# A change to a kernel

A Trainium2 kernel in raw Bass. Each change is traced through the code before it is run; then its result is given, and at the end why.

## The inputs

From the reference program:

~~~python
D_MODEL = 1024
BATCH = 1
SEQ = 256
DEPTH = 2
GRID_W = 64
CTX_LEN = 256
EPS = 1e-6
F_FLOOR = 1e-20
N_MOD = 6
HG_WIDTH = 512
HG_HEADS = 4
HG_DIM = HG_WIDTH // HG_HEADS
CHUNK = 16
SC_WIDTH = 512
SC_HALF = SC_WIDTH // 2
CONV_W = 3
IN_COLS = 5 * HG_WIDTH + 3 * SC_WIDTH
SPLITS = tuple(HG_WIDTH * i for i in range(1, 6)) + (5 * HG_WIDTH + SC_WIDTH, 5 * HG_WIDTH + 2 * SC_WIDTH)
PEER_HEADS = 8
PEER_QDIM = 256
PEER_HALF = PEER_QDIM // 2
N_KEYS = 128
N_EXPERTS = N_KEYS * N_KEYS
PEER_TOPK = 16
PEER_BLOCK = 128
DEPTH_2 = 4
N_MIXERS = 3
N_META = 16
NORM_EPS = 1e-6
FOX_HEADS = 16
FOX_HEAD_DIM = D_MODEL // FOX_HEADS
FOX_Q_BLOCK = 128
FOX_IN = 4 * D_MODEL + FOX_HEADS
GLA_HEADS = 4
GLA_DK = D_MODEL // 2 // GLA_HEADS
GLA_DV = D_MODEL // GLA_HEADS
GLA_GATE_RANK = 16
GLA_GATE_NORMALIZER = 16.0
GLA_CHUNK = 64
GLA_QK = GLA_HEADS * GLA_DK
GLA_V = GLA_HEADS * GLA_DV
GLA_IN = 2 * GLA_QK + 2 * GLA_V + GLA_GATE_RANK
GDN_HEADS = 8
GDN_DK = 128
GDN_DV = 128
def setup_inputs(seed=0):
    out = dict(first_inputs(seed))
    for name, value in second_inputs(seed + 1).items():
        if name != "x":
            out[name + "_2"] = value
    return out
def setup_inputs(seed=0):
    import zlib
    import numpy as np
    out = dict(_drawn_inputs(seed))
    spreads = {}
    factors = {'ctx': 2.673,
     'c_ctx': 3.692,
     'fox_q_gain_2': 8.0,
     'fox_k_gain_2': 8.0,
     'gla_o_gain_2': 4.93,
     'gdn_o_gain_2': 7.38}
    for name, (base, spread) in spreads.items():
        noise = np.random.default_rng([zlib.crc32(name.encode()), seed]).standard_normal(out[name].shape)
        drawn = base * np.exp(spread * noise) if base else spread * noise
        out[name] = __import__('jax').numpy.asarray(drawn.astype(out[name].dtype))
    for name, factor in factors.items():
        out[name] = (out[name] * factor).astype(out[name].dtype)
    return out
~~~

## The kernel

This version passes the check below. Parts that the changes do not touch are left out, as marked.

~~~python
import numpy as np
from collections import namedtuple
from contextlib import ExitStack, contextmanager
import concourse.bass as bass
from concourse import mybir
from concourse.alu_op_type import AluOpType as ALU
F32 = mybir.dt.float32
F32R = mybir.dt.float32r
I32 = mybir.dt.int32
U32 = mybir.dt.uint32
ACT = mybir.ActivationFunctionType
AX = mybir.AxisListType.X
P = 128
D = 1024
KD = D // P
EPS = 1e-6
SEQ = 256
TWO = 2 * SEQ
DEPTH = 2
HG_HEADS = 4
GRID_W = 64
PEER_HEADS = 8
TOPK = 16
N_KEYS = 128
SEL = PEER_HEADS * TOPK
LEVELS = 7
META = 16
T2 = META + SEQ
TILES2 = ((0, 128), (128, 128), (256, 16))
FOX_HEADS = 16
DK_FOX = 64
GDN_HEADS = 8
D_FF = 2816
KF = D_FF // P
# ... lines 35 to 37 left out
NEG = -1e30
SMALL = {}
def small_columns():
    at = 0
    for name, n in (("c_ctx", KD), ("c", KD), ("b_mod", DEPTH * 48), ("norm1_g", DEPTH * KD),
                    ("norm2_g", DEPTH * KD), ("conv_w", DEPTH * 12), ("lb_logits", DEPTH * 8),
                    ("final_g", KD), ("norm_mix_2", 4 * KD), ("norm_ffn_2", 4 * KD),
                    ("fox_q_gain_2", 2), ("fox_k_gain_2", 2), ("gla_b_alpha_2", 4),
                    ("gla_o_gain_2", 2), ("gdn_conv_w_2", 96), ("gdn_o_gain_2", 1)):
        SMALL[name] = (at, n)
        at += n
    return at
N_SMALL = small_columns()
# ... lines 51 to 58 stand in the diff
N_CONST = const_columns()
def constants():
    c = np.zeros((P, N_CONST), np.float32)
    def put(name, value):
        a, n = CONST[name]
        c[:, a:a + n] = value
    i = np.arange(P)
# ... lines 66 to 72 stand in the diff
    fwd = np.zeros((P, LEVELS, P), np.float32)
    for l in range(LEVELS):
        m = 1 << l
        same = (i[:, None] // (2 * m)) == (i[None, :] // (2 * m))
        left = (i // m) % 2 == 0
        fwd[:, l] = same & left[:, None] & ~left[None, :]
        both[:, l] = same & (left[:, None] != left[None, :])
# ... lines 80 to 86 stand in the diff
    def __init__(self, nc):
        self.nc, self.stages, self.used, self.done = nc, 0, 0, 0
@contextmanager
def stage(k, name, signals):
    k.stages += 1
    sems = [k.nc.alloc_semaphore(f"{name}_{s}_{k.stages}") for s in signals.split()]
    with k.nc.Block(no_gpsimd_drain=True) as block:
        yield block, namedtuple("Signals", signals)(*sems)
    if sems:
        k.nc.clear_and_free_semaphores(sems)
    k.nc.all_engine_barrier()
def sbuf(k, es, name, shape, dtype=F32):
    k.stages += 1
    return es.enter_context(k.nc.sbuf_tensor(f"{name}_{k.stages}", shape, dtype))
# ... lines 101 to 109 left out
def plan_weights(a):
    units = []
    def chunks(w, order):
        for c in order:
            units.append((w[c], w.shape[-1]))
    for l in range(DEPTH):
        chunks(a.w_mod[l], range(48))
    for l in range(DEPTH):
        chunks(a.w_in[l], range(32))
        chunks(a.w_out[l], range(8))
        chunks(a.peer_wq[l], range(16))
    for i in range(4):
        kind, j = i % 3, i // 3
        w_in, extra, w_out = {0: (a.fox_w_in_2, a.fox_w_f, a.fox_w_out_2), 1: (a.gla_w_in_2, a.gla_w_a, a.gla_w_out_2),
                              2: (a.gdn_w_in_2, a.gdn_w_ab, a.gdn_w_out_2)}[kind]
        chunks(w_in[j], range(w_in.shape[1]))
        chunks(extra[j], range(extra.shape[1]))
# ... lines 127 to 135 left out
def load_unit(k, sp, u):
    if u < len(k.units):
        src, n = k.units[u]
        sp.dma_start(k.ring[:, u % RING, 0:n], src).then_inc(k.landed[u % RING], 16)
class Norm:
# ... lines 141 to 146 left out
        self.total = sbuf(k, es, "total", [P, T])
        self.rstd = self.total
        self.bank = k.bank[BANKS - 1][:, 0:T]
# ... lines 150 to 154 left out
    def act_root(self, act, s):
        act.wait_ge(s.sum, 1)
        act.activation(self.rstd[:, :], self.bank, ACT.Ln, scale=1.0 / D, bias=self.k.eps[:, 0:1]).then_inc(s.logged, 1)
        act.wait_ge(s.logged, 1)
        act.activation(self.rstd[:, :], self.rstd[:, :], ACT.Exp, scale=-0.5).then_inc(s.root, 1)
# ... lines 160 to 166 left out
    def pe_sum(self, pe, s):
        pe.wait_ge(s.added, KD - 1)
        pe.matmul(self.bank, self.k.ones, self.total[:, :], start=True, stop=True).then_inc(s.sum, 1)
    def dve_add(self, dve, s):
        for c in range(1, KD):
# ... lines 172 to 174 left out
            dve.tensor_tensor(self.total[:, :], self.sq[:, 0, :] if c == 1 else self.total[:, :], self.sq[:, c, :],
                              ALU.add).then_inc(s.added, 1)
# ... lines 177 to 191 left out
        def _(act):
            norm.act_squares(act, s)
            norm.act_root(act, s)
        @block.tensor
        def _(pe):
            norm.pe_sum(pe, s)
        @block.vector
        def _(dve):
            norm.dve_add(dve, s)
            for c in range(KD):
                norm.dve_scale(dve, s, c)
def project(k, name, outs, x, evict, by=None, extra="", finish=None, split_x=None, norm=None, tables=False):
# ... lines 204 to 206 left out
    before = k.done
    k.done += n_units
    KT, T = x.shape[1], x.shape[2]
# ... lines 210 to 213 left out
    with ExitStack() as es, stage(k, name, signals) as (block, s):
        if split_x is None:
            high, low = (sbuf(k, es, n, [P, KT, T], F32R) for n in ("x_high", "x_low"))
        else:
            high, low = split_x
# ... lines 219 to 226 left out
        def _(sp):
            for u in range(n_units):
                sp.wait_ge(s.w_low, u + 1)
                load_unit(k, sp, first + u + RING)
        @block.tensor
        def _(pe):
            if norm is not None:
                norm.pe_sum(pe, s)
            for u, (c, j) in enumerate(unit_of):
                n, m, t0, nt = outs[c]
                if j == 0 and c >= BANKS:
                    old = c - BANKS
                    pe.wait_ge(took[by(old)], sum(by(i) == by(old) for i in range(old + 1)))
                pe.wait_ge(s.w_low, u + 1)
                slot = u % SPLIT
                for i in range(min(KD, KT - j * KD)):
# ... lines 243 to 245 left out
                    cols = slice(i * m, i * m + P)
# ... lines 247 to 264 left out
        def _(act):
# ... lines 266 to 268 left out
            def begin(first_units):
# ... lines 270 to 274 left out
                if split_x is None:
                    for t in range(KT):
# ... lines 277 to 279 left out
                        act.copy(high[:, t, :], x[:, t, :]).then_inc(s.x_high, 1)
# ... lines 281 to 305 left out
def copy(k, eng, out, in_):
    if eng is k.nc.scalar:
        return eng.copy(out, in_)
    return eng.tensor_copy(out, in_)
# ... lines 310 to 313 left out
        def _(pe):
            for g, group in enumerate(groups):
                if g >= BANKS:
                    pe.wait_ge((s.act_took, s.dve_took)[g % 2], (g - BANKS) // 2 + 1)
                for i, (out, in_) in enumerate(group):
                    m, n = in_.shape
                    last = pe.transpose(k.bank[g % BANKS][0:n, i * P:i * P + m], in_, k.ident[0:m, 0:m])
                last.then_inc(s.turned, 1)
# ... lines 322 to 330 left out
        def _(act):
            take(act, 0, s.act_took)
        @block.vector
        def _(dve):
            take(dve, 1, s.dve_took)
def modulation(k):
    with ExitStack() as es:
        cond = sbuf(k, es, "cond", [P, KD, 2])
        parts = sbuf(k, es, "parts", [P, KD, 2, 2], F32R)
        with stage(k, "cond", "done high") as (block, s):
            @block.scalar
            def _(act):
                act.activation(cond[:, :, 0], k.small("c_ctx"), ACT.Silu)
                act.activation(cond[:, :, 1], k.small("c"), ACT.Silu).then_inc(s.done, 1)
                act.wait_ge(s.done, 1)
                act.copy(parts[:, :, 0, :], cond[:, :, :]).then_inc(s.high, 1)
            @block.vector
            def _(dve):
                dve.wait_ge(s.high, 1)
                dve.tensor_tensor(parts[:, :, 1, :], cond[:, :, :], parts[:, :, 0, :].bitcast(F32), ALU.subtract)
# ... lines 351 to 353 left out
        with stage(k, "modulate", "w_high w_low took turned added multiplied") as (block, s):
            rows = sbuf(k, es, "rows", [4, 2, 4 * P])
            w_high, w_low = (sbuf(k, es, n, [P, 2, 4, D], F32R) for n in ("w_high", "w_low"))
            fold = k.const("fold")[0:4, :]
            @block.sync
            def _(sp):
                for u in range(n_units):
                    sp.wait_ge(s.w_low, u + 1)
                    load_unit(k, sp, u + RING)
# ... lines 363 to 398 left out
            def _(dve):
                def take(g):
                    dve.wait_ge(s.turned, g + 1)
                    l, c = divmod(4 * g, 48)
                    bias = k.small("b_mod")[:, 4 * g:4 * g + 4].unsqueeze(2).broadcast_to([P, 4, 2])
# ... lines 404 to 418 left out
        total = sbuf(k, es, "total", [P, 8])
# ... lines 420 to 440 left out
        def _(act):
            load_tables(act)
            act.wait_ge(s.subs, 2)
            act.activation(e[:, :, :], e[:, :, :], ACT.Exp).then_inc(s.exps, 1)
# ... lines 445 to 450 left out
        low = sbuf(k, es, "low", [P, 2, HG_HEADS, SEQ])
        high = sbuf(k, es, "high", [P, 2, HG_HEADS, SEQ])
        @block.scalar
        def _(act):
            for d in range(2):
                act.activation(high[:, d, :, :], z[:, d * HG_HEADS:(d + 1) * HG_HEADS, :], ACT.Sigmoid).then_inc(s.sig, 1)
            for d in range(2):
                act.activation(key[:, d, :, :], z[:, d * HG_HEADS:(d + 1) * HG_HEADS, :], ACT.Sigmoid, scale=-1.0).then_inc(s.keyed, 1)
            load_tables(act)
            for d in range(2):
                act.wait_ge(s.fed, d + 1)
                act.activation(low[:, d, :, :], low[:, d, :, :], ACT.Ln).then_inc(s.logs, 1)
                act.activation(high[:, d, :, :], high[:, d, :, :], ACT.Ln).then_inc(s.logs, 1)
        @block.gpsimd
        def _(pool):
            for d in range(2):
                pool.wait_ge(s.keyed, d + 1)
                up = k.upper[:, l, d * HG_HEADS:(d + 1) * HG_HEADS].unsqueeze(2).broadcast_to([P, HG_HEADS, SEQ])
                pool.tensor_tensor(key[:, d, :, :], key[:, d, :, :], up, ALU.mult)
# ... lines 470 to 495 left out
        steps = LEVELS + 2
        shape = lambda m: [P, HG_HEADS, SEQ // (2 * m), m]
# ... lines 498 to 508 left out
        def _(pool):
            for j in range(2, steps):
                if j >= 4:
                    pool.wait_ge(s.scaled, j - 2)
                differences(pool, j).then_inc(s.apart, 1)
        @block.scalar
        def _(act):
            act.activation(gate, gate, ACT.Silu)
            load_tables(act)
            for j in range(1, steps):
                if j == 1:
                    act.wait_ge(s.first_apart, 1)
                else:
                    act.wait_ge(s.apart, j - 1)
                act.activation(dif[:, j % 3, :, :, :], dif[:, j % 3, :, :, :], ACT.Exp).then_inc(s.decayed, 1)
# ... lines 524 to 580 left out
        def _(pool):
            conv.run(pool, s)
# ... lines 583 to 634 left out
        turned = sbuf(k, es, "turned", [P, 2, 2, HG_HEADS, P])
        @block.scalar
        def _(act):
            for h in range(HG_HEADS):
                act.activation(dec[:, 0, h, :], bc[:, 0, h, :], ACT.Exp, scale=-1.0, bias=bc[:, 0, h, SEQ - 1:SEQ])
            act.activation(dec[:, 1, :, :], bc[:, 1, :, :], ACT.Exp, scale=-1.0).then_inc(s.grown, 1)
# ... lines 641 to 675 left out
        order = Order(pool, s.conv)
# ... lines 677 to 694 left out
    t0, t1 = seqs[0] * SEQ, (seqs[-1] + 1) * SEQ
# ... lines 696 to 730 left out
SLOTS = 8
# ... lines 732 to 742 left out
def peer_experts(k, a, l, tiles, qr, hT):
# ... lines 744 to 749 left out
    with ExitStack() as es, stage(k, "experts", slots + " keys scored took step chosen spread grown weights dotted "
# ... lines 751 to 754 left out
        rows = sbuf(k, es, "rows", [P, SLOTS - 2, 2 * D])
# ... lines 756 to 759 left out
        where = sbuf(k, es, "where", [P, 2, TOPK], U32)
# ... lines 761 to 763 left out
        lowest = sbuf(k, es, "lowest", [P, 4])
        total = sbuf(k, es, "total", [P, 4])
# ... lines 766 to 780 left out
        def _(sp):
            sp.dma_start(keys[:, :, :], a.peer_subkeys[l]).then_inc(s.keys, 16)
        @block.gpsimd
        def _(pool):
            for n in range(N):
                i, e = divmod(n, SEL)
                if e % TOPK == 0:
                    pool.wait_ge(s.chosen, n // TOPK + 1)
                if n >= SLOTS:
                    pool.wait_ge(s.summed, n - SLOTS + 1)
                pool.indirect_dma_start(slot(n), None, table, bass.IndirectOffsetOnAxis(ap=expert[:, i % 2, e:e + 1], axis=0)
                                        ).then_inc(landed[n % SLOTS], 16)
# ... lines 793 to 828 left out
        def _(act):
# ... lines 830 to 834 left out
            def exps(g):
                act.wait_ge(s.spread, g + 1)
                act.activation(top[:, g % 4, :], top[:, g % 4, :], ACT.Exp, bias=lowest[:, g % 4:g % 4 + 1],
                               accum_out=total[:, g % 4:g % 4 + 1]).then_inc(s.grown, 1)
# ... lines 839 to 848 left out
            for pair in range(N // 2):
# ... lines 850 to 862 left out
                act.activation(gelu[:, pair % 4, :], products[:, i % 2, e:e + 2], ACT.Gelu).then_inc(s.gelu, 1)
                if e % TOPK == 0:
                    act.wait_ge(s.weights, g + 1)
                act.wait_ge(s.gelu, pair + 1)
# ... lines 867 to 869 left out
                for j in range(2):
# ... lines 871 to 873 left out
                    act.mul(diag[:, (n + j) % 4, :], k.ident, weighed[:, pair % 4, j:j + 1]).then_inc(s.diag, 1)
# ... lines 875 to 877 left out
        def _(dve):
            full = [P, TOPK, TOPK]
            steps = 0
            def choose(g):
                nonlocal steps
                i, h = divmod(g, PEER_HEADS)
                pair = lambda ap: [ap[:, c, :] for c in range(2)]
                dve.wait_ge(s.took, 4 * i + h // 2 + 1)
                values = [scores[:, c, :] for c in (2 * h, 2 * h + 1)]
                for kind in range(2):
                    if kind == 0:
                        sets = list(zip(values, pair(best), pair(where)))
                    else:
# ... lines 891 to 893 left out
                        dve.tensor_tensor(cand[:, :, :], best[:, 0, :].unsqueeze(2).broadcast_to(full),
                                          best[:, 1, :].unsqueeze(1).broadcast_to(full), ALU.add).then_inc(s.step, 1)
# ... lines 896 to 919 left out
                dve.tensor_scalar(lowest[:, g % 4:g % 4 + 1], top[:, g % 4, 0:1], -1.0, None, ALU.mult).then_inc(s.spread, 1)
                dve.tensor_scalar(part[:, 0, :], pos[:, :], 4, None, ALU.logical_shift_right)
                dve.tensor_scalar(part[:, 1, :], pos[:, :], TOPK - 1, None, ALU.bitwise_and).then_inc(s.step, 1)
# ... lines 923 to 929 left out
                iota = k.const("iota").unsqueeze(1).broadcast_to(full)
# ... lines 931 to 949 left out
                dve.scalar_tensor_tensor(out=expert[:, i % 2, h * TOPK:(h + 1) * TOPK], in0=index[:, 0, :], scalar=float(N_KEYS),
                                         in1=index[:, 1, :], op0=ALU.mult, op1=ALU.add).then_inc(s.chosen, 1)
            def weigh(g):
# ... lines 953 to 955 left out
                dve.reciprocal(total[:, g % 4:g % 4 + 1], total[:, g % 4:g % 4 + 1]).then_inc(s.step, 1)
# ... lines 957 to 960 left out
            def add_out(i):
                t = tiles[i]
                dve.wait_ge(s.turned, i + 1)
                cols = slice(t * P, (t + 1) * P)
# ... lines 965 to 1009 left out
def turn_values(k, name, values, v):
    transpose_chunks(k, name, [(v[0:n, i, c * P:(c + 1) * P], values[:, c, t0:t0 + n])
                               for i, (t0, n) in enumerate(TILES2) for c in range(KD)])
def head_norms(k, name, sets, ones, width, mean=True, gated=None):
    chunks = [(x, c) for x, _ in sets for c in range(KD)]
    with ExitStack() as es, stage(k, name, "squares summed logged root normed") as (block, s):
        sq = sbuf(k, es, "sq", [P, len(chunks), T2])
        rstd = sbuf(k, es, "rstd", [P, len(chunks), T2])
        @block.scalar
        def _(act):
            load_tables(act)
            for n, (x, c) in enumerate(chunks):
                act.activation(sq[:, n, :], x[:, c, :], ACT.Square).then_inc(s.squares, 1)
            for n in range(len(chunks)):
                act.wait_ge(s.summed, n + 1)
                act.activation(rstd[:, n, :], k.bank[n % BANKS][:, 0:T2], ACT.Ln, scale=1.0 / width if mean else 1.0,
                               bias=k.eps[:, 0:1]).then_inc(s.logged, 1)
            for n in range(0, len(chunks), 2):
                act.wait_ge(s.logged, n + 2)
                act.activation(rstd[:, n:n + 2, :], rstd[:, n:n + 2, :], ACT.Exp, scale=-0.5).then_inc(s.root, 1)
        @block.tensor
        def _(pe):
            for n in range(len(chunks)):
                pe.wait_ge(s.squares, n + 1)
                if n >= BANKS:
                    pe.wait_ge(s.logged, n - BANKS + 1)
                pe.matmul(k.bank[n % BANKS][:, 0:T2], ones, sq[:, n, :], start=True, stop=True).then_inc(s.summed, 1)
        @block.vector
        def _(dve):
            for n in range(0, len(chunks), 2):
                dve.wait_ge(s.root, n // 2 + 1)
                x, c = chunks[n]
                dve.scalar_tensor_tensor(out=x[:, c:c + 2, :], in0=x[:, c:c + 2, :], scalar=sets[n // KD][1], in1=rstd[:, n:n + 2, :],
                                         op0=ALU.mult, op1=ALU.mult).then_inc(s.normed, 1)
            if gated is not None:
                out, gate = gated
                dve.wait_ge(s.normed, len(chunks) // 2)
                dve.tensor_tensor(out, sets[0][0], gate, ALU.mult)
def fox(k, a, j, norm):
    H = k.H
    with ExitStack() as es:
        q = sbuf(k, es, "q", [P, KD, T2])
# ... lines 1052 to 1058 stand in the diff
                if c == 32:
                    return copy(k, eng, f[:, 0, :], bank[0:FOX_HEADS, 0:T2])
                return copy(k, eng, (q, kk, values, gate)[c // 8][:, c % 8, :], bank[:, 0:T2])
            project(k, "fox_in", [(1, P, 0, T2)] * 32 + [(1, FOX_HEADS, 0, T2)], H[:, :, 0:T2], evict, norm=norm)
            turn_values(k, "fox_values", values, v)
        gq, gk = k.small("fox_q_gain_2")[:, j:j + 1], k.small("fox_k_gain_2")[:, j:j + 1]
        with ExitStack() as es2, stage(k, "fox_gates", "order absd expd lned") as (block, s):
            tmp = sbuf(k, es2, "tmp", [FOX_HEADS, T2])
# ... lines 1067 to 1079 stand in the diff
                act.wait_ge(s.absd, 1)
                act.activation(tmp[:, :], tmp[:, :], ACT.Exp, scale=-1.0).then_inc(s.expd, 1)
                act.wait_ge(s.expd, 1)
                act.activation(tmp[:, :], tmp[:, :], ACT.Ln, bias=k.one[0:FOX_HEADS, 0:1]).then_inc(s.lned, 1)
                act.activation(gate[:, :, :], gate[:, :, :], ACT.Sigmoid)
        head_norms(k, "qk_norms", [(q[:, :, :], k.qgain[:, 0:1]), (kk[:, :, :], gk)], k.ones64, DK_FOX)
        fox_attention(k, q, kk, v, gate, f)
# ... lines 1087 to 1217 stand in the diff
    NH = 4
    with ExitStack() as es:
        q = sbuf(k, es, "q", [P, NH, T2])
        kk = sbuf(k, es, "k", [P, NH, T2])
        v = sbuf(k, es, "v", [P, 3, D])
        r = sbuf(k, es, "r", [P, KD, T2])
        low = sbuf(k, es, "low", [16, T2])
# ... lines 1225 to 1228 left out
        with ExitStack() as inner:
            values = sbuf(k, inner, "values", [P, KD, T2])
            def evict(eng, c, bank, s):
                if c == 24:
                    return copy(k, eng, low[:, :], bank[0:16, 0:T2])
                if c >= NH:
                    out = kk[:, c - NH, :] if c < 8 else values[:, c - 8, :] if c < 16 else r[:, c - 16, :]
                    return copy(k, eng, out, bank[:, 0:T2])
                if eng is k.nc.scalar:
# ... lines 1238 to 1241 left out
        with ExitStack() as es2, stage(k, "gla_gates", "made order ready expd lned") as (block, s):
# ... lines 1243 to 1245 left out
            def _(pool):
                pool.memset(att[:, :, :, :], 0.0)
            @block.tensor
            def _(pe):
                for h in range(NH):
                    last = pe.matmul(k.bank[h][:, 0:T2], alpha[:, h * P:(h + 1) * P], low[:, :], start=True, stop=True)
                last.then_inc(s.made, 1)
            @block.vector
            def _(dve):
                order = Order(dve, s.order)
                bias = k.small("gla_b_alpha_2")
# ... lines 1257 to 1270 left out
            def _(act):
                load_tables(act)
                act.wait_ge(s.ready, 1)
                act.activation(tmp[:, :, :], tmp[:, :, :], ACT.Exp, scale=-1.0).then_inc(s.expd, 1)
                act.wait_ge(s.expd, 1)
                act.activation(tmp[:, :, :], tmp[:, :, :], ACT.Ln, bias=k.one[:, 0:1]).then_inc(s.lned, 1)
        gla_attention(k, q, kk, b, att, r)
        with ExitStack() as es2, stage(k, "gla_mix", "mixed dve_took squares summed logged root") as (block, s):
# ... lines 1279 to 1281 left out
            def _(pe):
                for c in range(KD):
# ... lines 1284 to 1287 left out
                    last.then_inc(s.mixed, 1)
# ... lines 1289 to 1295 left out
            def _(act):
                for c in range(KD):
                    act.wait_ge(s.mixed, c + 1)
# ... lines 1299 to 1304 left out
                act.activation(rstd[:, :, :], rstd[:, :, :], ACT.Exp, scale=-0.5).then_inc(s.root, 1)
# ... lines 1306 to 1317 left out
def gla_attention(k, q, kk, b, att, gate):
    NH = 4
    whole, full_tiles = T2, 2 * P
    steps = [("diag", 0)] + [("level", l) for l in range(LEVELS)] + [("cross", 0), ("cross", 1)]
    with ExitStack() as es, stage(k, "gla_attend", "apart decayed scaled scored took order") as (block, s):
# ... lines 1323 to 1334 left out
        def blocks(j):
            kind, l = steps[j]
# ... lines 1337 to 1343 left out
        def _(pool):
            for j in range(1, len(steps)):
                view, middle, near, far = spans(*steps[j])
                if j >= 3:
                    pool.wait_ge(s.scaled, j - 1)
                out = dif[:, j % 2, :, :]
                pool.tensor_tensor(view(out, 0), middle(b[:, :, :]).broadcast_to(near), view(b[:, :, :], 0), ALU.subtract)
                pool.tensor_tensor(view(out, 1), view(b[:, :, :], 1), middle(b[:, :, :]).broadcast_to(far), ALU.subtract).then_inc(s.apart, 1)
# ... lines 1352 to 1363 left out
        def _(dve):
            order = Order(dve, s.order)
            def factors(j):
                if j >= 2:
                    dve.wait_ge(s.scored, j - 1)
# ... lines 1369 to 1378 left out
            def take(j):
                kind, l = steps[j]
                dve.wait_ge(s.scored, j + 1)
                for n, (i, t0, t1, m) in enumerate(blocks(j)):
                    data = banks(j)[n][0:m, :].rearrange("p (h t) -> p h t", h=NH)[:, :, 0:t1 - t0]
                    out = att[0:m, i, :, t0:t1]
                    if kind == "level":
                        mask = k.fwd[0:m, l, 0:t1 - t0].bitcast(I32).unsqueeze(1).broadcast_to([m, NH, t1 - t0])
# ... lines 1387 to 1391 left out
            def take_diag():
                dve.wait_ge(s.scored, 1)
                for n, (i, t0, t1, m) in enumerate(blocks(0)):
                    data = banks(0)[n][0:m, :].rearrange("p (h t) -> p h t", h=NH)[:, :, 0:t1 - t0]
                    mask = k.both[0:m, LEVELS, 0:t1 - t0].unsqueeze(1).broadcast_to([m, NH, t1 - t0])
# ... lines 1397 to 1418 left out
def gdn(k, a, norm):
    H = k.H
    NH = GDN_HEADS
    with ExitStack() as es:
        qkv = sbuf(k, es, "qkv", [P, 24, T2])
        gate = sbuf(k, es, "gate", [P, NH, T2])
        rows = sbuf(k, es, "rows", [NH, 6, T2])
        o = sbuf(k, es, "o", [P, NH, T2])
        with ExitStack() as es1:
# ... lines 1428 to 1441 left out
            def evict(eng, c, bank, s):
# ... lines 1443 to 1445 left out
                if eng is k.nc.scalar and 3 <= j <= 14:
                    eng.wait_ge(s.convolved, j - 2)
                    pair = qkv[:, 2 * j - 6:2 * j - 4, :]
# ... lines 1449 to 1471 left out
            def _(act):
                load_tables(act)
                act.activation(ea[:, :], k.gdn_ab[:, 0:1], ACT.Exp)
                act.wait_ge(s.ready, 1)
                act.activation(tmp[:, :], tmp[:, :], ACT.Exp, scale=-1.0).then_inc(s.expd, 1)
                act.wait_ge(s.expd, 1)
                act.activation(tmp[:, :], tmp[:, :], ACT.Ln, bias=k.one[0:NH, 0:1]).then_inc(s.lned, 1)
                act.activation(rows[:, 1, :], rows[:, 1, :], ACT.Sigmoid)
                act.activation(gate[:, :, :], gate[:, :, :], ACT.Silu)
# ... lines 1481 to 1486 left out
def gdn_tile(k, i, qkv, rows, state, o):
    NH = GDN_HEADS
    t0, n = TILES2[i]
    levels = LEVELS if n == P else 4
    cols = slice(t0, t0 + n)
    q, kk, v = (qkv[:, c * NH:(c + 1) * NH, cols] for c in range(3))
    G = 2
    with ExitStack() as es:
# ... lines 1495 to 1506 left out
        with ExitStack() as es1, stage(k, "gdn_a", "spread grown apart faded order made products turned") as (block, s):
# ... lines 1508 to 1514 left out
            def _(pe):
                for h in range(NH):
                    pick = k.ident[0:NH, h:h + 1]
                    at = slice((h % 4) * P, (h % 4) * P + n)
# ... lines 1519 to 1525 left out
                for h in range(NH):
                    at = slice((h % 4) * P, (h % 4) * P + n)
# ... lines 1528 to 1531 left out
                for h in range(NH):
                    at = slice((h % 4) * P, (h % 4 + 1) * P)
# ... lines 1534 to 1593 left out
            def _(pool):
                for j, (l, g) in enumerate(steps):
                    if j >= G:
                        pool.wait_ge(s.lower, j - G + 1)
                        if l == 1:
                            pool.wait_ge(s.took, j - G + 1)
                    mask = k.fwd[0:n, l, 0:n].unsqueeze(1).broadcast_to([n, 4, n])
                    pool.tensor_tensor(grp(UM, g), grp(U, g), mask, ALU.mult).then_inc(s.masked, 1)
# ... lines 1602 to 1627 left out
            def _(act):
                for j, (l, g) in enumerate(steps[G:], G):
                    act.wait_ge(s.lower, j + 1)
                    if j >= 2 * G:
                        act.wait_ge(s.twice, j - 2 * G + 1)
                    act.copy(grp(Z, g), bank4(g, n)[:, :, 0:n]).then_inc(s.copied, 1)
# ... lines 1634 to 1700 left out
        high, low = (sbuf(k, es, n, [P, KF, T2], F32R) for n in ("hidden_high", "hidden_low"))
        gate = sbuf(k, es, "gate", [P, 2, T2])
        hidden = sbuf(k, es, "hidden", [P, 2, T2])
        def make_high(act, j, s):
            act.wait_ge(s.dve_took, j + 1)
            act.copy(high[:, j, :], hidden[:, j % 2, :]).then_inc(s.high, 1)
        def make_low(dve, j, s):
            dve.wait_ge(s.high, j + 1)
            dve.tensor_tensor(low[:, j, :], hidden[:, j % 2, :], high[:, j, :].bitcast(F32), ALU.subtract).then_inc(s.low, 1)
# ... lines 1710 to 1731 left out
        def _(sp):
            sp.dma_start(k.Y[:, :, 0:META], a.meta).then_inc(s.loaded, 16)
            sp.wait_ge(s.loaded, 16)
# ... lines 1735 to 1741 left out
        before = norm("norm_mix_2", i)
# ... lines 1743 to 1749 left out
        both = sbuf(k, es, "both", [P, LEVELS + 1, P], I32)
# ... lines 1751 to 1761 left out
        k.qgain = sbuf(k, es, "qgain", [P, 1])
        k.eps = sbuf(k, es, "eps", [P, 1])
        k.one = sbuf(k, es, "one", [P, 1])
        k.bank = [es.enter_context(nc.psum_tensor(f"bank{i}", [P, 512], F32)) for i in range(BANKS)]
        k.small = lambda name: k.small_sb[:, SMALL[name][0]:SMALL[name][0] + SMALL[name][1]]
        k.const = lambda name: k.const_sb[:, CONST[name][0]:CONST[name][0] + CONST[name][1]]
        k.ident, k.ones, k.ones64, k.causal = (k.const(n) for n in ("ident", "ones", "ones64", "causal"))
        k.fwd = k.const("fwd").rearrange("p (l n) -> p l n", l=LEVELS)
        k.both = both
# ... lines 1771 to 1776 left out
            def _(sp):
                for dst, src in ((k.small_sb[:, :], a.small), (k.const_sb[:, :], a.const), (both[:, :, :], a.both),
                                 (k.fox_b[:, :], a.fox_b), (k.gdn_ab[:, :], a.gdn_ab), (k.alpha[:, :], a.gla_w_alpha2_2[0]), (k.X[:, :, :], a.tokens)):
                    sp.dma_start(dst, src).then_inc(s.loaded, 16)
                for u in range(RING):
                    load_unit(k, sp, u)
                sp.wait_ge(s.loaded, 16 * 7)
            @block.vector
            def _(dve):
                dve.memset(k.eps[:, :], EPS)
                dve.memset(k.one[:, :], 1.0)
# ... lines 1788 to 1798 left out
        def _(sp):
            sp.dma_start(out, src).then_inc(k.stored, 16)
            sp.wait_ge(k.stored, 16)
def features(v):
    return np.asarray(v).reshape(-1, P).T
def weights(w, cols=None):
# ... lines 1805 to 1819 left out
    for name, (at, n) in SMALL.items():
# ... lines 1821 to 1823 left out
    const, both = constants()
# ... lines 1825 to 1857 left out
~~~

## The check

Each version is built for the chip and then run in the instruction-level simulator with its race detector on. The run must end, and the outputs must be finite and agree with the reference within bounds. A version can fail by a data race, a semaphore race, a deadlock, NaN or inf, wrong values, a read of memory that it has not written, or a refusal by the build. The simulator fills memory that was never written with NaN and refuses most reads of bytes that still belong to an earlier tile.

## Change 1, to the kernel above

~~~diff
--- before.py
+++ after.py
@@ -51,8 +51,8 @@
 CONST = {}
 def const_columns():
     at = 0
-    for name, n in (("ident", P), ("ones", P), ("ones64", P), ("causal", 3 * P), ("decay_incl", P),
-                    ("decay_strict", P), ("fwd", LEVELS * P), ("iota", TOPK), ("pick", FOX_HEADS), ("fold", 2)):
+    for name, n in (("ident", P), ("ones", P), ("ones64", P), ("causal", 3 * P), ("causal_last", T2), ("pick2", FOX_HEADS), ("decay_incl", P),
+                    ("decay_strict", P), ("fwd", LEVELS * P), ("iota", TOPK), ("fold", 2)):
         CONST[name] = (at, n)
         at += n
     return at
@@ -66,7 +66,9 @@
     put("ident", np.eye(P))
     put("ones", 1.0)
     put("ones64", (i[:, None] // 64) == (i[None, :] // 64))
-    put("causal", np.concatenate([np.zeros((P, 2 * P)), np.where(i[None, :] > i[:, None], NEG, 0.0)], 1))
+    put("causal", np.concatenate([np.zeros((P, 2 * P)), np.where(i[None, :] > i[:, None], -NEG, 0.0)], 1))
+    put("causal_last", np.where(np.arange(T2)[None, :] > 2 * P + (i % 32)[:, None], -NEG, 0.0))
+    put("pick2", sum((i[:, None] == np.arange(FOX_HEADS)[None, :] + r) for r in (0, 32)))
     put("decay_incl", np.where(i[:, None] > i[None, :], NEG, 0.0))
     put("decay_strict", np.where(i[:, None] < i[None, :], 1.0, 0.0))
     both = np.zeros((P, LEVELS + 1, P), np.int32)
@@ -80,7 +82,6 @@
     both[:, LEVELS] = np.eye(P)
     put("fwd", fwd.reshape(P, -1))
     put("iota", np.arange(TOPK)[None, :])
-    put("pick", sum((i[:, None] == np.arange(FOX_HEADS)[None, :] + r) for r in (0, 64)))
     put("fold", (i[:, None] % 2) == np.arange(2)[None, :])
     return c, both.reshape(P, -1)
 class Program:
@@ -1052,7 +1053,7 @@
         kk = sbuf(k, es, "k", [P, KD, T2])
         v = sbuf(k, es, "v", [P, 3, D])
         gate = sbuf(k, es, "gate", [P, KD, T2])
-        f = sbuf(k, es, "f", [FOX_HEADS, 3, T2])
+        f = sbuf(k, es, "f", [FOX_HEADS, 2, T2])
         with ExitStack() as inner:
             values = sbuf(k, inner, "values", [P, KD, T2])
             def evict(eng, c, bank, s):
@@ -1067,13 +1068,12 @@
             @block.vector
             def _(dve):
                 order = Order(dve, s.order)
-                order(dve.tensor_scalar(k.qgain[:, 0:1], gq, DK_FOX ** -0.5, None, ALU.mult))
+                order(dve.tensor_scalar(k.qgain[:, 0:1], gq, -(DK_FOX ** -0.5), None, ALU.mult))
                 order(dve.tensor_scalar(f[:, 0, :], f[:, 0, :], k.fox_b[:, j:j + 1], None, ALU.add))
                 dve.scalar_tensor_tensor(out=tmp[:, :], in0=f[:, 0, :], scalar=-1.0, in1=f[:, 0, :], op0=ALU.mult, op1=ALU.max).then_inc(s.absd, 1)
                 dve.wait_ge(s.lned, 1)
                 order(dve.scalar_tensor_tensor(out=f[:, 0, :], in0=f[:, 0, :], scalar=0.0, in1=tmp[:, :], op0=ALU.min, op1=ALU.subtract))
                 order(dve.tensor_tensor_scan(f[:, 1, :], k.ones[0:FOX_HEADS, 0:1].broadcast_to([FOX_HEADS, T2]), f[:, 0, :], 0.0, ALU.mult, ALU.add))
-                order(dve.tensor_scalar(f[:, 2, :], f[:, 1, :], -1.0, None, ALU.mult))
             @block.scalar
             def _(act):
                 load_tables(act)
@@ -1087,131 +1087,188 @@
     project_residual_2(k, "fox_out", H[:, :, 0:T2])
 def fox_attention(k, q, kk, v, gate, f):
     H = k.H
-    steps = [(h, i) for h in range(FOX_HEADS) for i in range(3)]
+    steps = []
+    for g in range(4):
+        steps += [("last", g)] + [("head", 4 * g + j) for j in range(4)]
     NS = len(steps)
-    with ExitStack() as es, stage(k, "attention", "rows picked scored maxed negated exped rcp normed turned copied mixed gated") as (block, s):
-        sc = sbuf(k, es, "sc", [P, 3, T2])
-        pr = sbuf(k, es, "pr", [P, 3, T2])
-        pT = sbuf(k, es, "pT", [P, 2, 3, T2])
-        mx = sbuf(k, es, "mx", [P, 3])
-        nmx = sbuf(k, es, "nmx", [P, 3])
-        total = sbuf(k, es, "total", [P, 3])
-        inv = sbuf(k, es, "inv", [P, 3])
-        rows_q = sbuf(k, es, "rows_q", [80, T2])
-        rows_k = sbuf(k, es, "rows_k", [80, T2])
-        picked = sbuf(k, es, "picked", [80, 2, T2])
-        @block.sync
-        def _(sp):
-            sp.wait_ge(s.rows, 2)
-            sp.dma_start(rows_q[0:FOX_HEADS, :], f[:, 1, :]).then_inc(s.rows, 16)
-            sp.dma_start(rows_k[64:80, :], f[:, 2, :]).then_inc(s.rows, 16)
+    heads_to = [sum(kind == "head" for kind, _ in steps[:n + 1]) for n in range(NS)]
+    lasts_to = [sum(kind == "last" for kind, _ in steps[:n + 1]) for n in range(NS)]
+    with ExitStack() as es, stage(k, "attention", "cleared ends_high ends_low high low rows scored lowest exped rcp normed turned copied mixed gated") as (block, s):
+        q_high, q_low = (sbuf(k, es, n, [P, KD, 2 * P], F32R) for n in ("q_high", "q_low"))
+        end_high, end_low = (sbuf(k, es, n, [P, KD, P], F32R) for n in ("end_high", "end_low"))
+        k_high, k_low = (sbuf(k, es, n, [P, KD, T2], F32R) for n in ("k_high", "k_low"))
+        c_rows = sbuf(k, es, "c_rows", [48, T2], F32R)
+        pick = sbuf(k, es, "pick", [48, FOX_HEADS], F32R)
+        pick_last = sbuf(k, es, "pick_last", [48, 4 * P], F32R)
+        sc = sbuf(k, es, "sc", [P, 3, 384])
+        pr = sbuf(k, es, "pr", [P, 3, 384])
+        pT = sbuf(k, es, "pT", [P, 2, 384])
+        pL = sbuf(k, es, "pL", [P, 2, 384])
+        least = sbuf(k, es, "least", [P, 3, 2])
+        total = sbuf(k, es, "total", [P, 3, 2])
+        inv = sbuf(k, es, "inv", [P, 3, 2])
+        def parts(n):
+            if steps[n][0] == "head":
+                return [(slice(0, 128), 256), (slice(128, 384), 128)]
+            return [(slice(0, T2), None)]
+        def end_of(j):
+            return slice((j % 2) * DK_FOX, (j % 2 + 1) * DK_FOX), slice(j // 2, KD, 2), slice(32 * j, 32 * j + META)
         @block.gpsimd
         def _(pool):
-            pool.memset(rows_q[:, :], 1.0).then_inc(s.rows, 1)
-            pool.memset(rows_k[:, :], 1.0).then_inc(s.rows, 1)
-            pool.wait_ge(s.rows, 34)
-            for h in range(FOX_HEADS):
-                if h >= 2:
-                    pool.wait_ge(s.scored, 3 * (h - 1))
-                pool.tensor_tensor(picked[:, h % 2, :], rows_q[:, :], k.const("pick")[0:80, h:h + 1].broadcast_to([80, T2]),
-                                   ALU.mult).then_inc(s.picked, 1)
+            for ap in (end_high, end_low):
+                pool.tensor_copy(ap[:, :, :], k.causal[:, 0:P].unsqueeze(1).broadcast_to([P, KD, P])).then_inc(s.cleared, 1)
+            pool.tensor_copy(c_rows[0:32, :], k.causal[0:32, 0:1].broadcast_to([32, T2])).then_inc(s.cleared, 1)
         def score(pe, n):
-            h, i = steps[n]
-            t0, nq = TILES2[i]
-            nk = t0 + nq
-            lo = (h % 2) * DK_FOX
+            kind, h = steps[n]
+            bank = k.bank[n % 3]
             if n >= 3:
-                pe.wait_ge(s.maxed, n - 2)
-            bank = k.bank[n % 3][0:nq, 0:nk]
-            pe.matmul(bank, q[lo:lo + DK_FOX, h // 2, t0:t0 + nq], kk[lo:lo + DK_FOX, h // 2, 0:nk], start=True, stop=False)
-            pe.wait_ge(s.picked, h + 1)
-            pe.matmul(bank, picked[:, h % 2, t0:t0 + nq], rows_k[:, 0:nk], start=False, stop=True).then_inc(s.scored, 1)
+                pe.wait_ge(s.lowest, n - 2)
+            if kind == "last":
+                pe.wait_ge(s.low, 4 * (h + 1))
+                if n == 0:
+                    pe.wait_ge(s.ends_low, 4)
+                for j in range(4):
+                    own = slice((j % 2) * DK_FOX, (j % 2 + 1) * DK_FOX)
+                    c = 2 * h + j // 2
+                    for i, (qq, kx) in enumerate(((end_high, k_high), (end_high, k_low), (end_low, k_high))):
+                        pe.matmul(bank[:, 0:T2], qq[own, c, :], kx[own, c, :], start=(j == 0 and i == 0), stop=False)
+                if n == 0:
+                    pe.wait_ge(s.rows, 2)
+                pe.matmul(bank[:, 0:T2], pick_last[:, h * P:(h + 1) * P], c_rows[:, :], start=False, stop=True).then_inc(s.scored, 1)
+                return
+            own = slice((h % 2) * DK_FOX, (h % 2 + 1) * DK_FOX)
+            for t0, nk in ((0, P), (P, 2 * P)):
+                out = bank[:, t0:t0 + nk]
+                for i, (qq, kx) in enumerate(((q_high, k_high), (q_high, k_low), (q_low, k_high))):
+                    pe.matmul(out, qq[own, h // 2, t0:t0 + P], kx[own, h // 2, 0:nk], start=(i == 0), stop=False)
+                last = pe.matmul(out, pick[:, h:h + 1].broadcast_to([48, P]), c_rows[:, 0:nk], start=False, stop=True)
+            last.then_inc(s.scored, 1)
         def turn(pe, n):
-            h, i = steps[n]
-            t0, nq = TILES2[i]
+            kind, h = steps[n]
             pe.wait_ge(s.normed, n + 1)
             if n >= 2:
                 pe.wait_ge(s.copied, n - 1)
-            for j in range(i + 1):
-                k0, nk = TILES2[j]
-                last = pe.transpose(k.bank[3 + n % 2][0:nk, j * P:j * P + nq], pr[0:nq, n % 3, k0:k0 + nk], k.ident[0:nq, 0:nq])
+            bank = k.bank[3 + n % 2]
+            cuts = (0, 128, 256) if kind == "head" else (0, 128, 256)
+            for j, k0 in enumerate(cuts):
+                nk = P if kind == "head" else TILES2[j][1]
+                last = pe.transpose(bank[0:nk, j * P:(j + 1) * P], pr[:, n % 3, k0:k0 + nk], k.ident)
             last.then_inc(s.turned, 1)
-        def mix(pe, h):
-            pe.wait_ge(s.copied, 3 * h + 3)
+        def mix(pe, n):
+            kind, h = steps[n]
+            if kind == "last":
+                return
+            pe.wait_ge(s.copied, n + 1)
             if h % 2 == 0 and h >= 4:
                 pe.wait_ge(s.gated, h // 2 - 1)
             lo = (h % 2) * DK_FOX
-            for j, (k0, nk) in enumerate(TILES2):
-                last = pe.matmul(k.bank[5 + (h // 2) % 2][lo:lo + DK_FOX, k0:T2], v[0:nk, j, h * DK_FOX:(h + 1) * DK_FOX],
-                                 pT[0:nk, h % 2, j, k0:T2], start=(j == 0), stop=(j == 2))
+            bank = k.bank[5 + (h // 2) % 2]
+            vv = lambda j: v[0:TILES2[j][1], j, h * DK_FOX:(h + 1) * DK_FOX]
+            t = pT[:, h % 2, :]
+            pe.matmul(bank[lo:lo + DK_FOX, 0:2 * P], vv(0), t[:, 0:2 * P], start=True, stop=False)
+            pe.matmul(bank[lo:lo + DK_FOX, P:2 * P], vv(1), t[:, 2 * P:3 * P], start=False, stop=True)
+            for j in range(3):
+                nk = TILES2[j][1]
+                at = j * P + 32 * (h % 4)
+                last = pe.matmul(bank[lo:lo + DK_FOX, 2 * P:T2], vv(j), pL[0:nk, (h // 4) % 2, at:at + META], start=(j == 0), stop=(j == 2))
             last.then_inc(s.mixed, 1)
         @block.tensor
         def _(pe):
+            pe.wait_ge(s.cleared, 3)
             for n in range(NS + 3):
                 if n < NS:
                     score(pe, n)
                 if 2 <= n < NS + 2:
                     turn(pe, n - 2)
-                if n >= 3 and (n - 3) % 3 == 2:
-                    mix(pe, (n - 3) // 3)
+                if n >= 3:
+                    mix(pe, n - 3)
         @block.vector
         def _(dve):
+            def make_low(c):
+                for x, high, low in ((q, q_high, q_low), (kk, k_high, k_low)):
+                    dve.wait_ge(s.high, 2 * c + (1 if x is q else 2))
+                    n = low.shape[2]
+                    dve.tensor_tensor(low[:, c, :], x[:, c, 0:n], high[:, c, :].bitcast(F32), ALU.subtract).then_inc(s.low, 1)
+            dve.wait_ge(s.cleared, 3)
+            for j in range(4):
+                dve.wait_ge(s.ends_high, j + 1)
+                own, chunks, cols = end_of(j)
+                dve.tensor_tensor(end_low[own, chunks, cols], q[own, chunks, 2 * P:T2], end_high[own, chunks, cols].bitcast(F32),
+                                  ALU.subtract).then_inc(s.ends_low, 1)
+            make_low(0)
+            make_low(1)
+            dve.wait_ge(s.rows, 1)
+            dve.tensor_tensor(c_rows[32:48, :], f[:, 1, :], c_rows[0:FOX_HEADS, :].bitcast(F32), ALU.subtract).then_inc(s.rows, 1)
             for n in range(NS + 3):
                 if n < NS:
-                    h, i = steps[n]
-                    t0, nq = TILES2[i]
-                    nk = t0 + nq
                     b = n % 3
                     dve.wait_ge(s.scored, n + 1)
                     if n >= 3:
                         dve.wait_ge(s.exped, n - 2)
-                    dve.tensor_tensor_reduce(sc[0:nq, b, 0:nk], k.bank[n % 3][0:nq, 0:nk],
-                                             k.causal[0:nq, 2 * P - t0:2 * P - t0 + nk], 1.0, NEG, ALU.add, ALU.max,
-                                             mx[0:nq, b:b + 1]).then_inc(s.maxed, 1)
+                    for i, (cols, mask) in enumerate(parts(n)):
+                        if mask is None:
+                            allowed = k.const("causal_last")
+                        else:
+                            allowed = k.causal[:, mask:mask + cols.stop - cols.start]
+                        last = dve.tensor_tensor_reduce(sc[:, b, cols], k.bank[b][:, cols], allowed, 1.0, -NEG, ALU.add, ALU.min,
+                                                        least[:, b, i:i + 1])
+                    last.then_inc(s.lowest, 1)
+                if n < NS and n % 5 in (2, 3) and n // 5 < 3:
+                    make_low(2 * (n // 5) + n % 5)
                 if 1 <= n <= NS:
                     m = n - 1
-                    i = steps[m][1]
-                    t0, nq = TILES2[i]
-                    nk = t0 + nq
                     b = m % 3
                     dve.wait_ge(s.exped, m + 1)
-                    dve.reciprocal(inv[0:nq, b:b + 1], total[0:nq, b:b + 1]).then_inc(s.rcp, 1)
-                if n < NS:
-                    b, nq = n % 3, TILES2[steps[n][1]][1]
-                    dve.wait_ge(s.maxed, n + 1)
-                    dve.tensor_scalar(nmx[0:nq, b:b + 1], mx[0:nq, b:b + 1], -1.0, None, ALU.mult).then_inc(s.negated, 1)
-                if 1 <= n <= NS:
-                    b = m % 3
-                    nq = TILES2[i][1]
+                    np_ = len(parts(m))
+                    dve.reciprocal(inv[:, b, 0:np_], total[:, b, 0:np_]).then_inc(s.rcp, 1)
                     dve.wait_ge(s.rcp, m + 1)
-                    dve.tensor_scalar(pr[0:nq, b, 0:nk], pr[0:nq, b, 0:nk], inv[0:nq, b:b + 1], None, ALU.mult).then_inc(s.normed, 1)
-                if n >= 3 and (n - 3) % 6 == 5:
-                    pair = (n - 3) // 6
+                    for i, (cols, _) in enumerate(parts(m)):
+                        last = dve.tensor_scalar(pr[:, b, cols], pr[:, b, cols], inv[:, b, i:i + 1], None, ALU.mult)
+                    last.then_inc(s.normed, 1)
+                if n >= 3 and steps[n - 3][0] == "head" and steps[n - 3][1] % 2 == 1:
+                    pair = steps[n - 3][1] // 2
                     dve.wait_ge(s.mixed, 2 * pair + 2)
                     dve.tensor_tensor(H[:, pair, 0:T2], k.bank[5 + pair % 2][:, 0:T2], gate[:, pair, :], ALU.mult).then_inc(s.gated, 1)
         @block.scalar
         def _(act):
+            def make_high(c):
+                act.copy(q_high[:, c, :], q[:, c, 0:2 * P]).then_inc(s.high, 1)
+                act.copy(k_high[:, c, :], kk[:, c, :]).then_inc(s.high, 1)
+            act.wait_ge(s.cleared, 3)
+            for j in range(4):
+                own, chunks, cols = end_of(j)
+                act.copy(end_high[own, chunks, cols], q[own, chunks, 2 * P:T2]).then_inc(s.ends_high, 1)
+            make_high(0)
+            make_high(1)
+            act.copy(pick_last[:, :].rearrange("p (h n) -> p h n", n=32), k.const("pick2")[0:48, :].unsqueeze(2).broadcast_to([48, FOX_HEADS, 32]))
+            act.copy(pick[:, :], k.const("pick2")[0:48, :])
+            act.copy(c_rows[0:FOX_HEADS, :], f[:, 1, :]).then_inc(s.rows, 1)
             for n in range(NS + 2):
                 if n < NS:
-                    i = steps[n][1]
-                    t0, nq = TILES2[i]
-                    nk = t0 + nq
                     b = n % 3
-                    act.wait_ge(s.negated, n + 1)
+                    act.wait_ge(s.lowest, n + 1)
                     if n >= 3:
                         act.wait_ge(s.turned, n - 2)
-                    act.activation(pr[0:nq, b, 0:nk], sc[0:nq, b, 0:nk], ACT.Exp, bias=nmx[0:nq, b:b + 1],
-                                   accum_out=total[0:nq, b:b + 1]).then_inc(s.exped, 1)
+                    for i, (cols, _) in enumerate(parts(n)):
+                        last = act.activation(pr[:, b, cols], sc[:, b, cols], ACT.Exp, scale=-1.0, bias=least[:, b, i:i + 1],
+                                              accum_out=total[:, b, i:i + 1])
+                    last.then_inc(s.exped, 1)
+                if n < NS and n % 5 in (1, 2) and n // 5 < 3:
+                    make_high(2 * (n // 5) + 1 + n % 5)
                 if n >= 2:
                     m = n - 2
-                    h, i = steps[m]
-                    t0, nq = TILES2[i]
+                    kind, h = steps[m]
                     act.wait_ge(s.turned, m + 1)
-                    if i == 0 and h >= 2:
-                        act.wait_ge(s.mixed, h - 1)
-                    for j in range(i + 1):
-                        nk = TILES2[j][1]
-                        last = act.copy(pT[0:nk, h % 2, j, t0:t0 + nq], k.bank[3 + m % 2][0:nk, j * P:j * P + nq])
+                    bank = k.bank[3 + m % 2]
+                    if kind == "head":
+                        if h >= 2:
+                            act.wait_ge(s.mixed, h - 1)
+                        last = act.copy(pT[:, h % 2, :], bank[:, 0:384])
+                    else:
+                        if h >= 2:
+                            act.wait_ge(s.mixed, 4 * (h - 1))
+                        act.copy(pL[:, h % 2, 0:256], bank[:, 0:256])
+                        last = act.copy(pL[0:META, h % 2, 256:384], bank[0:META, 256:384])
                     last.then_inc(s.copied, 1)
 def gla(k, a, norm):
     H = k.H
~~~

### Trace

1. Hunks in order.
- Constants: adds `causal_last` (T2 columns) and `pick2`, drops `pick`; `causal` flips to +1e30.
- `f` shrinks to 2 rows, the `f[:, 2, :]` write goes, `qgain` is negated.
- `steps`: 20 entries, one "last" and four "head" per group. New F32R buffers `q_*`, `k_*`, `end_*`, `c_rows`, `pick`, `pick_last`; new `pL`, `least`. New semaphores `cleared ends_high ends_low high low lowest`. The DMAs and `picked` go.
- Pool zeroes `end_*` and `c_rows[0:32]`.
- `score` uses banks 0-2, `turn` banks 3-4, `mix` banks 5-6.
- DVE: low parts, min-reduce, gating. ACT: high parts, Exp with `scale=-1.0`, copies to `pT` and `pL`.

2. Arithmetic. The bank holds −q·k/8 + c_k. The additive +1e30 masks future keys. `exp(-sc + least)` is then the softmax of q·k/8 − c_k, and the dropped c_q is constant per row. In "last" steps partition p maps to head 4h + p//32, both in `pick_last` (column h·128 + p, regrouped by 32) and in `end_of(j)` (chunk 2h + j//2, half j%2, columns 32j..32j+16). The mask `2P + i%32` fits. Padding rows hold only c_k and stay finite. `mix` reads `at = j*P + 32*(h%4)`, which matches. The algebra agrees.

3. First writes. `end_*` are zeroed whole. `c_rows` rows 0-31 are zeroed, 0-15 rewritten by ACT after `cleared` 3, and 32-47 written by DVE, so all 48 have a writer. `pr` for "last" has columns 0:272 written, and `turn` reads 0:128, 128:256, 256:272. For "head" 0:384 is written and read. `pL[0:META, 256:384]` is read only on 16 partitions (j=2). `f[:, 2]` has no printed reader left.

4. `low` count in `score`. n=0 needs 4, supplied by `make_low(0)` and `make_low(1)`. n=5 needs 8: DVE n=2,3 give chunks 2,3. n=10 needs 12 (n=7,8 give chunks 4,5). n=15 needs 16 (n=12,13 give chunks 6,7). ACT `make_high` at n=1,2 gives chunks 2,3, so `high` reaches 8 as `make_low(3)` needs. Heads 4g..4g+3 use chunks 2g and 2g+1, which the preceding "last" wait covers on the same PE queue. `rows`: ACT +1 after `pick_last` and `pick` on its FIFO queue, DVE +1 only after waiting for 1, so 2 is unambiguous.

5. Deadlock? DVE n=2 needs `high` 6 from ACT n=1, which needs only `lowest` 2. ACT n=2 waits `turned` 1; PE runs `turn(0)` after `score(2)` and needs `normed` 1 from DVE n=1. ACT at iteration n waits `turned` n−1; PE at iteration n runs `score(n)` (needs `lowest` n−2), then `turn(n-2)` (needs `normed` n−1 and `copied` n−3), all from earlier iterations. Head 2 is step 3: ACT iteration 5 waits `mixed` 1, given by `mix(1)` at PE iteration 4. "last" g=2 is step 10: it waits `mixed` 4, from step 4. Head 4 is step 6: `mix` at PE iteration 9 waits `gated` 1, from DVE iteration 5. The last gating, DVE n=22, waits `mixed` 16. No cycle appears.

6. Slot reuse. `score(n)` waits `lowest` n−2, so step n−3 has been read. `sc`/`least` wait `exped` n−2. `pr` waits `turned` n−2, which follows `normed`, which follows `rcp`, so `total` is covered too. `inv` slot b is rewritten at step m+3 after `exped` m+4, which follows `turned` m+1 and `normed` m+1. `pT` slot h%2 waits for `mixed` h−1. Bank 3+n%2 waits `copied` n−1. These close.

7. Two groups in one score bank. The second `start` clears the bits of the whole bank after the first group has finished, and the Trainium skill, "PSUM — Partial Sum Buffer", says only bits are cleared, so columns 0:128 keep their data. In `mix` the three groups also run one after another: 0:256 started, 128:256 accumulated, then 256:272 started. No open group loses its bits.

8. Row tiles in the "last" score. `own` alternates with j: j=0,2 use partitions 0-63, j=1,3 use partitions 64-127, each with K=64, and all twelve matmuls write `bank[:, 0:T2]` on all 128 partitions. Then `pick_last` (partitions 0-47) writes the same bank. There is no wait between j=0 and j=1, nor between any later pair; `rows` is waited only at n=0, and it comes from other engines, not from an earlier matmul. The same PSUM page states that different row tiles of one tiling mode cannot access a bank at the same time, that software must synchronise them, and that such writes raised the collision error. The Trainium skill, "TensorE: Matmul & The Clock Gate", states that matmuls in distinct row groups run concurrently, so program order does not separate them. Question: does any line order the (0,0) tile against the (64,0) tile? None does. This is a bank conflict met at step 0, on every schedule.

9. Comparison with the old code. There an odd head's K=64 matmul at row 64 was followed by a K=80 matmul, which spans more than 64 rows and is not the other 64-row tile; a `picked` wait stood between them as well, though it did not wait on the matmul. In the new code, odd heads follow `own` = 64:128 with `pick` at K=48 from partition 0, which fits the lower 64-row tile, into the same columns. That is a second instance of the conflict, first at step 2 (head 1), and the second group's first matmul at row 64 follows the `pick` matmul in that bank also.

10. Operand legality. `c_rows[32:48] = f[:, 1, :] − c_rows[0:16]` has both inputs at partition 0 and the output at 32. The `end_low` inputs start on the same partition. The F32R matmuls write 128 partitions from partition 0 with even column counts (272, 128, 256). For a step-0 stationary operand (`pick[:, h:h+1].broadcast_to([48, P])`) and for Pool writing F32R, the Trainium skill does not say; a build refusal there stays open.

11. Space per partition. `q_*` 16,384 B, `end_*` 8,192 B, `k_*` 17,408 B, `c_rows` 1,088 B, `pick_last` 2,048 B, `pick` 64 B, `sc` and `pr` 9,216 B, `pT` and `pL` 6,144 B: about 60.5 KB against about 17 KB before. The resident buffers (`ring`, `X`, `H`) are in left-out lines, so no total can be formed. The earlier `head_norms` stage holds 34,816 B over the same base, and the projection holds `values` plus its splits.

12. Weighing. Counts, first writes and arithmetic close. A refusal over space, the broadcast operand, or the mixed row tiles is possible but rests on unseen behaviour. The unsynchronised writes from row tiles 0 and 64 into one bank are shown by printed lines and occur in the first step of the stage. The forecast is a PSUM bank conflict in the "last" score, with a pass as the alternative should the detector accept queue order for these matmuls.

Verdict before the run: it fails with a data race (chance of passing: 36 in 100).

### Result

The version failed with a data race.

~~~text
PsumBankConflict: PSUM bank conflict (core 0): PE WRITE(bank0) and the earlier PE WRITE(bank0) both use PSUM bank 0, partitions 0-31, and nothing orders them: the earlier instruction is PE instruction #6095 and engine PE is only synchronized with PE instructions through #6092. PSUM collision: two Tensor Engine matmuls from different row tiles (stationary operands at SBUF partitions 0 and 64, tiling mode 64x128) write the same PSUM bank quadrant (partitions 0-127 and 0-127) without ordering. The PE array runs different row tiles of one tiling mode concurrently; on trn2 this is NRT error 1004 (PSUM_COLLISION) at 4 or more fp32 columns per matmul and silently wrong sums at 1-2 columns.
Prior Instruction I-24812 :  PE Matmult out=[dt.float32@bank0_set:[[512, 128], [1, 272]]] in=[dt.float32r@k_high_213_set:[[2176, 64], [1, 272]], dt.float32r@end_low_212_set:[[1024, 64], [1, 128]]] start_tensor_calc=False stop_tensor_calc=False tile_size=(64, 128) tile_position=(0, 0) 
Current Instruction I-24813 :  PE Matmult out=[dt.float32@bank0_set:[[512, 128], [1, 272]]] in=[dt.float32r@k_high_213_set+139264:[[2176, 64], [1, 272]], dt.float32r@end_high_211_set+65536:[[1024, 64], [1, 128]]] start_tensor_calc=False stop_tensor_calc=False tile_size=(64, 128) tile_position=(64, 0) 
~~~

## Trying a fix

Step 8 found this fault. PE instruction #6095, `end_low` times `k_high` at tile_position=(0, 0), is j=0's last product; the refused one at (64, 0) is j=1's first, both in bank0, with PE synchronized only through #6092. A completion wait must separate every row change, including step 9's odd heads.

~~~diff
--- before.py
+++ after.py
@@ -1094,5 +1094,6 @@
     heads_to = [sum(kind == "head" for kind, _ in steps[:n + 1]) for n in range(NS)]
     lasts_to = [sum(kind == "last" for kind, _ in steps[:n + 1]) for n in range(NS)]
-    with ExitStack() as es, stage(k, "attention", "cleared ends_high ends_low high low rows scored lowest exped rcp normed turned copied mixed gated") as (block, s):
+    tile_changes = 0
+    with ExitStack() as es, stage(k, "attention", "cleared ends_high ends_low high low rows tiled scored lowest exped rcp normed turned copied mixed gated") as (block, s):
         q_high, q_low = (sbuf(k, es, n, [P, KD, 2 * P], F32R) for n in ("q_high", "q_low"))
         end_high, end_low = (sbuf(k, es, n, [P, KD, P], F32R) for n in ("end_high", "end_low"))
@@ -1119,4 +1120,9 @@
                 pool.tensor_copy(ap[:, :, :], k.causal[:, 0:P].unsqueeze(1).broadcast_to([P, KD, P])).then_inc(s.cleared, 1)
             pool.tensor_copy(c_rows[0:32, :], k.causal[0:32, 0:1].broadcast_to([32, T2])).then_inc(s.cleared, 1)
+        def change_tile(pe, last):
+            nonlocal tile_changes
+            tile_changes += 1
+            last.then_inc(s.tiled, 1)
+            pe.wait_ge(s.tiled, tile_changes)
         def score(pe, n):
             kind, h = steps[n]
@@ -1128,9 +1134,11 @@
                 if n == 0:
                     pe.wait_ge(s.ends_low, 4)
-                for j in range(4):
+                for j in (0, 2, 1, 3):
                     own = slice((j % 2) * DK_FOX, (j % 2 + 1) * DK_FOX)
                     c = 2 * h + j // 2
                     for i, (qq, kx) in enumerate(((end_high, k_high), (end_high, k_low), (end_low, k_high))):
-                        pe.matmul(bank[:, 0:T2], qq[own, c, :], kx[own, c, :], start=(j == 0 and i == 0), stop=False)
+                        last = pe.matmul(bank[:, 0:T2], qq[own, c, :], kx[own, c, :], start=(j == 0 and i == 0), stop=False)
+                    if j >= 2:
+                        change_tile(pe, last)
                 if n == 0:
                     pe.wait_ge(s.rows, 2)
@@ -1141,6 +1149,10 @@
                 out = bank[:, t0:t0 + nk]
                 for i, (qq, kx) in enumerate(((q_high, k_high), (q_high, k_low), (q_low, k_high))):
-                    pe.matmul(out, qq[own, h // 2, t0:t0 + P], kx[own, h // 2, 0:nk], start=(i == 0), stop=False)
+                    last = pe.matmul(out, qq[own, h // 2, t0:t0 + P], kx[own, h // 2, 0:nk], start=(i == 0), stop=False)
+                if h % 2 == 1:
+                    change_tile(pe, last)
                 last = pe.matmul(out, pick[:, h:h + 1].broadcast_to([48, P]), c_rows[:, 0:nk], start=False, stop=True)
+                if h % 2 == 1 and t0 == 0:
+                    change_tile(pe, last)
             last.then_inc(s.scored, 1)
         def turn(pe, n):
~~~

Each last step runs j=0,2, waits, runs j=1,3, waits, then adds `pick_last`; each odd head waits three times. That makes 4·2 + 8·3 = 32 counts of `tiled`, all raised by an earlier matmul of the same queue, so no cycle appears. Reuse of a bank by a later step is already ordered through `lowest`. What remains is one more semaphore and a later fault, such as a value outside the bounds, that the first stop hid. Chance of passing: 82 in 100.

The patched version passed the check.

The pass confirms that ordering the row tiles inside each score bank clears the conflict; the patched version was not run on a chip. It cures the fault and keeps the split parts, giving up the overlap between the two row tiles there. "must separate every row change" is too wide: between steps in different banks the row changes without such a wait, and matmuls recast into one row tile need none. The odd-head waits were not tested alone.

## Why change 1 failed

What decides the case is the rule that step 8 cites from the PSUM page: two different row tiles of one tiling mode may not write one bank × quadrant at the same time, and software has to order them. At 272 columns a chip meets error 1004 too.

Before the change each score bank took one head's 64-row product and then one 80-row product, which needs more than a 64-row tile, so the two 64-row tiles never shared a bank within a step. Between steps, the wait on `maxed` stood in front of the bank's reuse.

The trace in hindsight. Step 8 decided it.

Step 7 is false in "the three groups": `mix` has two per head, one started on 0:256 and continued on 128:256, one started on 256:272.

The runs got past the build, which settles the refusals left open in steps 10 to 12: space, the broadcast `pick` operand and Pool writing F32R were accepted. Step 11 rested on left-out resident buffers. Step 9 guessed that a 48-row operand takes the lower 64-row tile. The message does not show that pair, and the patched version orders it as well, so no run tested the guess alone. The pass bears out the arithmetic of step 2 and the counts of steps 4 to 6.

To carry over. When a change makes several matmuls of at most 64 rows write one PSUM bank, list each stationary operand's row tile: its start partition and its tiling mode. Writes from different row tiles of one mode, such as those at partitions 0 and 64 here, to the same bank × quadrant must be ordered by a wait on completion or an explicit drain, or be recast into one row tile or moved to different banks.
